# A change to a kernel

A Trainium2 kernel in raw Bass for eight cores. Each change is traced through the code before it is run; then its result is given, and at the end why.

## The inputs

From the reference program:

~~~python
D_MODEL = 1024
BATCH = 8
SEQ = 2048
DEPTH = 1
DEC_BATCH = 128
DEC_SEQ = 1
PAST_LEN = 16384
MIX = D_MODEL
POOL_WIDTH = MIX // 2
POOL_WINDOWS = (2, 4, 8, 16)
POOL_GROUPS = len(POOL_WINDOWS)
POOL_GROUP_W = POOL_WIDTH // POOL_GROUPS
POOL_HIST = max(POOL_WINDOWS) - 1
CONV_CH = MIX - POOL_WIDTH
CONV_K = 31
CONV_HIST = CONV_K - 1
IN_COLS = POOL_WIDTH + 2 * CONV_CH
N_MEM = 256
MEM_HEADS = 4
MEM_HEAD_DIM = D_MODEL // MEM_HEADS
D_FF = -(-8 * D_MODEL // (3 * 256)) * 256
EPS = 1e-6
def setup_inputs(seed: int = 0) -> dict:
    key = jax.random.key(seed)
    ks = jax.random.split(key, 32)
    f32 = jnp.float32
    def nrm(k, shape, scale=1.0):
        return jax.random.normal(k, shape, f32) * scale
    def gain(k, shape):
        return 1.0 + 0.05 * jax.random.normal(k, shape, f32)
    return {
        "x_prompt": nrm(ks[0], (BATCH, SEQ, D_MODEL)),
        "x_sample": nrm(ks[1], (DEC_BATCH, DEC_SEQ, D_MODEL)),
        "mem_prompt": nrm(ks[2], (BATCH, N_MEM, D_MODEL)),
        "state_pool": nrm(ks[3], (DEPTH, DEC_BATCH, POOL_HIST, POOL_WIDTH)),
        "state_conv": nrm(ks[4], (DEPTH, DEC_BATCH, CONV_HIST, CONV_CH), 0.5),
        "cache_mem_k": nrm(ks[5], (DEPTH, DEC_BATCH, N_MEM, MEM_HEADS, MEM_HEAD_DIM)),
        "cache_mem_v": nrm(ks[6], (DEPTH, DEC_BATCH, N_MEM, MEM_HEADS, MEM_HEAD_DIM)),
        "g_mix": gain(ks[7], (DEPTH, D_MODEL)),
        "w_in": nrm(ks[8], (DEPTH, D_MODEL, IN_COLS), D_MODEL ** -0.5),
        "pool_map_w": nrm(ks[9], (DEPTH, POOL_GROUPS, POOL_GROUP_W, POOL_GROUP_W), POOL_GROUP_W ** -0.5),
        "pool_map_b": nrm(ks[10], (DEPTH, POOL_WIDTH), 0.02),
        "pool_scale": gain(ks[11], (DEPTH, POOL_WIDTH)),
        "conv_dw_w": nrm(ks[12], (DEPTH, CONV_K, CONV_CH), CONV_K ** -0.5),
        "conv_dw_b": nrm(ks[13], (DEPTH, CONV_CH), 0.02),
        "conv_ln_g": gain(ks[14], (DEPTH, CONV_CH)),
        "conv_ln_b": nrm(ks[15], (DEPTH, CONV_CH), 0.02),
        "w_out": nrm(ks[16], (DEPTH, MIX, D_MODEL), MIX ** -0.5),
        "g_attn": gain(ks[17], (DEPTH, D_MODEL)),
        "g_mem": gain(ks[18], (DEPTH, D_MODEL)),
        "w_q": nrm(ks[19], (DEPTH, D_MODEL, D_MODEL), D_MODEL ** -0.5),
        "w_k": nrm(ks[20], (DEPTH, D_MODEL, D_MODEL), D_MODEL ** -0.5),
        "w_v": nrm(ks[21], (DEPTH, D_MODEL, D_MODEL), D_MODEL ** -0.5),
        "w_o": nrm(ks[22], (DEPTH, D_MODEL, D_MODEL), D_MODEL ** -0.5),
        "g_ffn": gain(ks[23], (DEPTH, D_MODEL)),
        "w_gate": nrm(ks[24], (DEPTH, D_MODEL, D_FF), D_MODEL ** -0.5),
        "w_up": nrm(ks[25], (DEPTH, D_MODEL, D_FF), D_MODEL ** -0.5),
        "w_down": nrm(ks[26], (DEPTH, D_FF, D_MODEL), D_FF ** -0.5),
        "g_final": gain(ks[27], (D_MODEL,)),
    }
~~~

## The kernel

This version passes the check below. Parts that the changes do not touch are left out, as marked.

~~~python
from contextlib import ExitStack
import numpy as np
import concourse.bass as bass
import concourse.mybir as mybir
from concourse.bass_utils import run_bass_kernel_spmd
F32 = mybir.dt.float32
BF16 = mybir.dt.bfloat16
AF = mybir.ActivationFunctionType
ALU = mybir.AluOpType
AX = mybir.AxisListType
D = 1024
SEQ = 2048
# ... lines 13 to 39 left out
STAGE = {e: s for s, es in {
    "sample_sums": ("win_sp", "win_s", "ect", "ect_sum", "cy_s"),
    "softmax_stats": ("mx", "nb", "rc", "mx_s", "nb_s", "rc_s"),
    "norm_rstd": ("lnv", "rstd", "tln", "trs", "s_ln", "s_rstd"),
    "ln_steps": ("ln_mean", "ln_msq", "ln_var", "ln_sub"),
    "pool_head": ("head", "pooled_all"),
    "filled": ("onesf", "g0", "a0", "ones", "qz0", "pz0"),
# ... lines 47 to 56 left out
    def up(self, name, *key, by=1):
        stage = STAGE.get(name, name)
        if stage not in self.sem:
            self.sem[stage] = self.es.enter_context(self.nc.semaphore(stage))
        self.count[stage] = self.count.get(stage, 0) + by
        self.value[(name,) + key] = self.sem[stage], self.count[stage]
        return self.sem[stage], by
    def dma(self, name, *key):
        return self.up(name, *key, by=16)
    def at(self, *key):
        return (None, 1) if self.counting else self.value[key]
# ... lines 68 to 71 left out
        return lambda *a, **k: self
class Banks:
    def __init__(self):
        self.next, self.freed_by, self.of = 0, {}, {}
    def take(self, freed_by, skip=(), tag=None):
        while self.next in skip:
            self.next = (self.next + 1) % 8
        b = self.next
        self.next = (b + 1) % 8
        old = self.freed_by.get(b)
        self.freed_by[b] = freed_by
        self.of[tag or freed_by] = b
        return b, old
def hcol(t):
    return 16 if t == 4 else TILES[t][0]
def norm_cols(key):
    if key[0] == "mem":
        return 0, NMEM
    if key[0] == "n2":
        return ATT[key[1]], 512
    return TILES[key[1]]
NORMS = ([("n1", 0), ("n1", 1), ("n1", 2), ("mem", 0), ("n1", 3), ("n1", 4)] + [("n2", a) for a in range(4)]
         + [("n3", t) for t in FFN_TILES] + [("n4", t) for t in FFN_TILES])
NORM_BEFORE = {k: NORMS[i - 1] for i, k in enumerate(NORMS) if i}
FFN_STEPS = [(bk, t, j) for bk in range(NBK) for t in FFN_TILES for j in range(BLOCKS[bk][1])]
TILE_STEPS = [(bk, t) for bk in range(NBK) for t in FFN_TILES]
# ... lines 98 to 110 stand in the diff
P_BEFORE = {n: max([i for i in range(n) if p_slot(i) == p_slot(n)], default=None) for n in range(NU)}
def build_program():
    nc = bass.Bass("TRN2", target_bir_lowering=False)
    def din(name, shape):
        return nc.dram_tensor(name, list(shape), F32, kind="ExternalInput").ap()
    def dout(name, shape):
        return nc.dram_tensor(name, list(shape), F32, kind="ExternalOutput").ap()
    x_d = din("x", [128, 8, NT])
    mem_d = din("mem", [128, 8, NMEM])
    sp_d = din("sp", [128, 4, 15, NS])
    sc_d = din("sc", [128, 4, 30, NS])
    ck_d = din("ck", [NS, 128, 8, NMEM])
    cv_d = din("cv", [NS, 128, 2, D])
    w_in_d = din("w_in", [128, 12, 8, 128])
    wmap_d = din("wmap", [128, 4, 128])
    w_out_d = din("w_out", [128, 8, D])
    w_q_d = din("w_q", [128, 8, D])
    w_qt_d = din("w_qt", [128, 8, D])
    w_k_d = din("w_k", [128, 8, 8, 128])
    w_v_d = din("w_v", [128, 8, D])
    w_o_d = din("w_o", [128, 8, D])
    w_f_d = din("w_ffn", [22, 128, 3 * D])
    con_d = din("consts", [128, NCON])
    id_d = din("ident", [128, 128])
    y_d = dout("y", [128, 8, NT])
    pp_d = dout("pool_p", [128, 4, 15])
# ... lines 137 to 141 left out
    with ExitStack() as es:
# ... lines 143 to 157 left out
        onesf = buf(101264, 512, F32)
        wmap = buf(101776, 1024, BF16, "p (g d) -> p g d", g=4)
        F = 103168
# ... lines 161 to 177 left out
        mem = buf(F + 87528, 8192, F32, "p (k m) -> p k m", k=8)
# ... lines 179 to 182 left out
        sq = buf(F + 102400, 4096, F32, "p (i x) -> p i x", i=2)
# ... lines 184 to 220 left out
        def bank(i):
            return ps_t[:, i, :]
        def bank16(i):
            return ps_t[:, i, :].bitcast(BF16).rearrange("p (f t) -> p f t", f=8)
        def small(i):
            return ps_t[:, i, 0:128].rearrange("p (k b) -> p k b", k=8)
        def unit_cols(n):
            c0 = ATT[n // 4] + 128 * (n % 4)
            return slice(c0, c0 + 128)
        def j_loads():
            return [(bk, j) for bk, (j0, nj) in enumerate(BLOCKS) for j in range(nj)]
        banks_of = {}
        def B_(*key):
            return banks_of["of"][key]
        def tensor_program(e, S):
            banks = Banks()
            banks_of["of"] = banks.of
            skip = []
            def bank_for(*freed_by, tag=None):
                b, old = banks.take(freed_by, skip, tag)
                if old:
                    e.wait_ge(*S.at(*old))
                return b
            def group(out, pairs):
                n = len(pairs)
                for i, (l, r) in enumerate(pairs):
                    ins = e.matmul(out=out, lhsT=l, rhs=r, start=(i == 0), stop=(i == n - 1))
                return ins
# ... lines 249 to 254 stand in the diff
            def token_sums(at):
                key = ("n2", at)
                b = bank_for("tln", at)
                e.wait_ge(*S.at(adder(key), *key, 7))
                for u in range(4):
                    i = e.matmul(out=bank(b)[:, u:u + 1], lhsT=acc0[:, 128 * u:128 * u + 128], rhs=onesf[:, 0:1], start=True,
                                 stop=True)
                i.then_inc(*S.up("tsum", at))
            def w_in_pair(t, j):
                n, h0 = TILES[t][1], hcol(t)
                rhs = [H[:, k, h0:h0 + n] for k in range(8)]
                if t == 0:
                    e.wait_ge(*S.at("w_in%d" % j))
                b = bank_for("glu", t, j)
                for k in range(8):
                    if j == 0:
                        e.wait_ge(*S.at("h", "n1", t, k))
                    i = e.matmul(out=bank(b)[:, 0:n], lhsT=w_in[:, 2 * j, k, :], rhs=rhs[k], start=(k == 0), stop=(k == 7))
                i.then_inc(*S.up("v_ps", t, j))
                b = bank_for("gr" if late(t) else "sig", t, j)
                group(bank(b)[:, 0:n], [(w_in[:, 2 * j + 1, k, :], rhs[k]) for k in range(8)]).then_inc(*S.up("g_ps", t, j))
            def w_in_a(t):
                n, h0 = TILES[t][1], hcol(t)
                for j in range(4):
                    if t == 0 and j % 2 == 0:
                        e.wait_ge(*S.at("w_in%d" % (4 + j // 2)))
# ... lines 281 to 283 left out
            def pool_map(q):
                for t in QT[q]:
                    n, h0 = TILES[t][1], hcol(t)
                    for g in range(4):
# ... lines 288 to 292 left out
                        e.wait_ge(*S.at("pooled", q, g))
# ... lines 294 to 327 left out
            def memory_rows(js, w, name, ready):
                for j in js:
                    if j % 2 == 0 and name == "k":
                        e.wait_ge(*S.at("w_k%d" % (j // 2)))
                    if j == 0:
                        if name == "v":
                            e.wait_ge(*S.at(ready))
                        e.wait_ge(*S.at("h", "mem", 0, 7))
# ... lines 336 to 338 left out
            def fold_k():
                e.wait_ge(*S.at("w_qt"))
                e.wait_ge(*S.at("KT", 7))
                for d in range(8):
                    for half in range(2):
                        b = bank_for(("Ma", "Mv")[half], d)
                        for hh in range(2):
                            h = 2 * half + hh
                            i = group(bank(b)[:, 256 * hh:256 * hh + 256],
                                      [(w_qt[:, 2 * h + ec, d * 128:(d + 1) * 128], KT[:, 2 * h + ec, :]) for ec in range(2)])
                        i.then_inc(*S.up("M_ps", d, half))
# ... lines 350 to 399 left out
                b = bank_for("pz")
                e.wait_ge(*S.at("p_s"))
                for mc in range(2):
                    i = e.transpose(out=bank16(b)[:, mc, :], in_=p_s[:, mc * 128:mc * 128 + 128], identity=idb)
                i.then_inc(*S.up("ts_ps"))
            def sample_values(k):
                if k == 0:
                    e.wait_ge(*S.at("pz"))
                e.wait_ge(*S.at("kv%d" % ((NS + k) % 3), NS + k))
                vb = ring[:, (NS + k) % 3, :].rearrange("p (c n) -> p c n", c=2)
                for mc in range(2):
                    for h in range(4):
                        i = e.matmul(out=bank(7)[32 * h:32 * h + 16, 256:512], lhsT=pz[:, 2 * h + mc, 16 * k:16 * k + 16],
                                     rhs=vb[:, mc, h * 256:h * 256 + 256], start=(k == 0 and mc == 0),
                                     stop=(k == NS - 1 and mc == 1), skip_group_check=True)
                i.then_inc(*S.up("kv_used", NS + k))
            def sample_o_turn():
                b = bank_for("oT")
                e.wait_ge(*S.at("o_s"))
                for c in range(2):
                    i = e.transpose(out=bank16(b)[:, c, :], in_=o_s[:, c * 128:c * 128 + 128], identity=idb)
                i.then_inc(*S.up("to_ps"))
            def sample_out():
                b = bank_for("xs")
                e.wait_ge(*S.at("oT"))
                for d in range(8):
# ... lines 426 to 444 stand in the diff
            norm_sum(("mem", 0))
            conv(0)
            norm_sum(("n1", 3))
            w_in_a(2)
            ln_sums(0)
            ln_sums(1)
            for j in range(4):
                w_in_pair(3, j)
            pool_map(0)
            conv(1)
            w_out_part(0, range(8))
            w_out_part(1, range(8))
            ln_sums(2)
            w_in_a(3)
            norm_sum(("n1", 4))
            pool_map(1)
            w_in_pair(4, 0)
            w_in_pair(4, 1)
            conv(2)
            w_in_pair(4, 2)
            w_in_pair(4, 3)
            ln_sums(3)
            w_out_part(2, range(8))
            w_in_a(4)
            pool_map(2)
            b = bank_for("s_rstd")
            e.wait_ge(*S.at("s_acc"))
            e.matmul(out=bank(b)[:, 0:NS], lhsT=onesf, rhs=ss[:, 8, :], start=True, stop=True).then_inc(*S.up("s_sum"))
            conv(3)
            w_out_part(3, range(8))
# ... lines 475 to 482 stand in the diff
            e.wait_ge(*S.at("h2s"))
            for j in range(8):
                i = group(small(b)[:, j, :], [(w_q[:, k, j * 128:(j + 1) * 128], H[:, k, 0:NS]) for k in range(8)])
            i.then_inc(*S.up("q_ps"))
            for n in range(NU):
                scores(n)
                if n == 0:
                    skip.append(7)
                    banks_of["before_samples"] = banks.freed_by[7]
                if n % 4 == 2 and n >= 6:
                    values((n - 6) // 4)
                if n >= 2:
                    turn(n - 2)
                if n == 1:
                    token_sums(1)
                if n == 4:
                    token_sums(2)
                if n == 6:
                    token_sums(3)
                if n == 2:
                    memory_rows(range(8), lambda k, j: w_v[:, k, j * 128:(j + 1) * 128], "v", "w_v")
                if n == 4:
                    fold_v()
                if n == 10 or n == 14:
                    norm_sum(("n3", 2 if n == 10 else 3))
                if n >= 2:
# ... lines 509 to 533 left out
            for bk, (j0, nj) in enumerate(BLOCKS):
                for t in FFN_TILES:
                    for j in range(nj):
# ... lines 537 to 542 left out
                        if bk == NBK - 1 and j == 0 and t in (4, 1, 0):
                            norm_sum(("n4", FFN_TILES[FFN_TILES.index(t) - 2]))
                        if j == 0 and pending:
                            down(*pending)
                        if bk == 0 and t == 2 and j == 3:
                            norm_sum(("n3", 4))
                        if bk == 0 and t == 3 and j == 1:
                            norm_sum(("n3", 1))
                        if bk == 0:
                            if t == 2 and j >= 2:
                                sample_values(j - 2)
                            if t == 3:
                                sample_values(4 + j)
                            if t == 4 and j < 3:
                                sample_values(10 + 2 * j)
                                sample_values(11 + 2 * j)
                            if t == 4 and j == 4:
                                sample_o_turn()
                            if t == 4 and j == 5:
                                sample_out()
                                skip.clear()
                                banks.freed_by[7] = ("o_s",)
                            if t == 1 and j == 1:
                                norm_sum(("n3", 0))
                    pending = (bk, t, i_tile)
                    i_tile += 1
            down(*pending)
            norm_sum(("n4", 1))
            norm_sum(("n4", 0))
        def scalar_program(e, S):
            def squares(key, k0, k1, ready):
                c0, n = norm_cols(key)
                src = mem if key[0] == "mem" else X
                for k in range(k0, k1):
                    if k == 0:
# ... lines 578 to 584 stand in the diff
            def norm_rstd(key):
                n = norm_cols(key)[1]
                r, s = acc[acc_of(key)][:, 0:n], bank(B_("lnv", *key))[:, 0:n]
                if key[0] == "n1" and late(key[1]):
# ... lines 589 to 595 stand in the diff
                e.activation(out=r, in_=r, func=AF.Exp, scale=-0.5).then_inc(*S.up("rstd", *key))
            def sigmoid(t, j):
                n = TILES[t][1]
                i = GATES.index((t, j))
                if late(t):
                    e.wait_ge(*S.at("gr", t, j))
                    e.activation(out=sg[:, i % 2, 0:n], in_=sg[:, i % 2, 0:n], func=AF.Sigmoid).then_inc(*S.up("sig", t, j))
                else:
                    e.wait_ge(*S.at("g_ps", t, j))
                    e.wait_ge(*S.at("glu", *GATES[i - 2]))
                    e.activation(out=sg[:, i % 2, 0:n], in_=bank(B_("sig", t, j))[:, 0:n], func=AF.Sigmoid).then_inc(
                        *S.up("sig", t, j))
            def a_copies(t):
                c0, n, o = PROMPT[t]
                for j in range(4):
                    e.wait_ge(*S.at("a_ps", t, j))
                    src = bank(B_("a_sb", t, j))
                    if j == 0:
                        e.wait_ge(*S.at("a_halo", Q_OF[t]))
                    e.activation(out=a[:, j, 15 + o:15 + o + n], in_=src[:, c0:c0 + n], func=AF.Copy).then_inc(
                        *S.up("a_sb", t, j))
            def conv_copy(q):
                for c in range(4):
                    e.wait_ge(*S.at("conv_ps", q, c))
                    src = bank(B_("cyv", QT[q][-1], c))
                    if q == 0 and c == 0:
                        e.wait_ge(*S.at("h", "mem", 0, 7))
# ... lines 623 to 672 left out
            def token_rstd(at):
                r = rs16[:, 4 * at:4 * at + 4]
                e.wait_ge(*S.at("tsum", at))
                e.activation(out=r, in_=bank(B_("tln", at))[:, 0:4], func=AF.Ln, scale=1.0 / D, bias=epsc).then_inc(
                    *S.up("tln", at))
                e.wait_ge(*S.at("tln", at))
                e.activation(out=r, in_=r, func=AF.Exp, scale=-0.5, bias=col(C_L16)).then_inc(*S.up("trs", at))
# ... lines 680 to 697 left out
            squares(("n1", 0), 0, 8, [("x0",)])
            norm_rstd(("n1", 0))
            squares(("n1", 1), 0, 8, [("x1",)])
            sigmoid(0, 0)
            norm_rstd(("n1", 1))
            sigmoid(0, 1)
            for i in range(2, 8):
                sigmoid(*GATES[i])
            squares(("n1", 2), 0, 8, [("x2",)])
            norm_rstd(("n1", 2))
            sigmoid(2, 0)
            sigmoid(2, 1)
            sigmoid(2, 2)
            squares(("mem", 0), 0, 8, [("mem",)])
            sigmoid(2, 3)
            norm_rstd(("mem", 0))
            squares(("n1", 3), 0, 8, [("x3",)])
            conv_copy(0)
            norm_rstd(("n1", 3))
            conv_sample()
            ln_squares(0)
            ln_squares(1)
            sigmoid(3, 0)
            ln_rstd(0)
            ln_rstd(1)
            sigmoid(3, 1)
            ln_silu(0)
            sigmoid(3, 2)
            ln_silu(1)
            sigmoid(3, 3)
            mapped(0)
            mapped(1)
            conv_copy(1)
            ln_squares(2)
            squares(("n1", 4), 0, 8, [("x4",)])
            ln_rstd(2)
            a_copies(3)
            norm_rstd(("n1", 4))
            ln_silu(2)
            mapped(2)
            sigmoid(4, 0)
            sigmoid(4, 1)
            conv_copy(2)
            ln_squares(3)
            sigmoid(4, 2)
            sigmoid(4, 3)
            e.wait_ge(*S.at("xo", 0, 7))
            e.activation(out=ss[:, 0:8, :], in_=X[:, :, 0:NS], func=AF.Square).then_inc(*S.up("s_sq"))
            ln_rstd(3)
            ln_silu(3)
            a_copies(4)
            mapped(3)
            e.wait_ge(*S.at("s_sum"))
            e.activation(out=ss[:, 9, :], in_=bank(B_("s_rstd"))[:, 0:NS], func=AF.Ln, scale=1.0 / D, bias=epsc).then_inc(
                *S.up("s_ln"))
            e.wait_ge(*S.at("s_ln"))
            e.activation(out=ss[:, 9, :], in_=ss[:, 9, :], func=AF.Exp, scale=-0.5).then_inc(*S.up("s_rstd"))
            conv_copy(3)
            ln_squares(4)
            squares(("n2", 0), 0, 4, [("xo", 2, 7)])
            ln_rstd(4)
            memory_copy(range(4), "k", kst, "kv_store")
            ln_silu(4)
# ... lines 761 to 767 stand in the diff
                e.wait_ge(*S.at("M_ps", d, 0))
# ... lines 769 to 774 stand in the diff
                exps(n)
                if n >= 2:
                    turned(n - 2)
                if n < 4:
                    squares(("n2", 2), 2 * n, 2 * n + 2, [("xo", 4, 7)])
                if n == 2:
                    token_rstd(1)
                    memory_copy(range(8), "v", vst, "kv_store")
                if n == 4:
                    token_rstd(2)
                    for i8 in range(8):
                        e.wait_ge(*S.at("N_ps", i8, 0))
                        e.activation(out=N[:, i8, 0:512], in_=bank(B_("Na", i8)), func=AF.Copy).then_inc(*S.up("Na", i8))
                if n in (4, 5):
                    squares(("n2", 3), 4 * n - 16, 4 * n - 12, [("xo", 0, 7), ("xo", 1, 7)])
                if n == 6:
                    token_rstd(3)
                for t, n0 in ((2, 7), (3, 11)):
                    if n in (n0, n0 + 1):
                        squares(("n3", t), 4 * (n - n0), 4 * (n - n0) + 4, [("xa", t - 2, 7)])
                    if n == n0 + 3:
                        norm_rstd(("n3", t))
                if n == 15:
                    squares(("n3", 4), 0, 4, [("xa", 2, 7)])
            e.wait_ge(*S.at("nb_s"))
            e.activation(out=p_s, in_=bank(7)[:, 0:256], func=AF.Exp, scale=0.0625, bias=st_s[:, 1:2],
                         accum_out=st_s[:, 2:3]).then_inc(*S.up("ex_s"))
            turned(14)
            for bk, (j0, nj) in enumerate(BLOCKS):
                for i, t in enumerate(FFN_TILES):
                    n = TILES[t][1]
                    for j in range(nj):
                        e.wait_ge(*S.at("gate_ps", bk, t, j))
                        i_step = FFN_STEPS.index((bk, t, j))
# ... lines 809 to 812 left out
                        if bk == 0:
# ... lines 814 to 818 left out
                            if t == 2 and j == 3:
                                norm_rstd(("n3", 4))
                            if t == 2 and j in (4, 5):
                                squares(("n3", 1), 4 * j - 16, 4 * j - 12, [("xa", 3, 7)])
                            if t == 3 and j == 1:
                                norm_rstd(("n3", 1))
# ... lines 825 to 829 left out
                            if t == 1 and j == 1:
                                norm_rstd(("n3", 0))
                        if bk == NBK - 1 and i >= 1 and j >= 1:
                            squares(("n4", FFN_TILES[i - 1]), 2 * j - 2, 2 * j, [("xf", bk, FFN_TILES[i - 1], 7)])
                        if bk == NBK - 1 and i >= 2 and j == 0:
                            norm_rstd(("n4", FFN_TILES[i - 2]))
            squares(("n4", 0), 0, 8, [("xf", NBK - 1, 0, 7)])
            norm_rstd(("n4", 1))
            norm_rstd(("n4", 0))
        def chunk_adds(e, S, key, k1, k2):
            n, name, t = norm_cols(key)[1], adder(key), acc[acc_of(key)]
            for k in range(k1, k2):
                if k == 1:
                    before = acc_before(key)
                    if before:
                        if before[0] == "n2":
                            e.wait_ge(*S.at("tsum", before[1]))
                        elif before[0] == "n1" and late(before[1]):
                            e.wait_ge(*S.at("sum", *before))
                        else:
                            e.wait_ge(*S.at("h", *before, 7))
                else:
                    e.wait_ge(*S.at(name, *key, k - 1))
                e.wait_ge(*S.at("sq", *key, k))
                e.tensor_tensor(out=t[:, 0:n], in0=sq[:, 0, 0:n] if k == 1 else t[:, 0:n], in1=sq[:, k % 2, 0:n],
                                op=ALU.add).then_inc(*S.up(name, *key, k))
        def vector_program(e, S):
            def norm_rows(key, gain, dst, src=None):
# ... lines 858 to 860 left out
                for k in range(8):
                    e.scalar_tensor_tensor(out=dst(k), in0=src[:, k, c0:c0 + n], scalar=col(gain + k),
                                           in1=acc[acc_of(key)][:, 0:n], op0=ALU.mult, op1=ALU.mult).then_inc(
                        *S.up("h", *key, k))
            def h_late(t):
                c0, n = TILES[t]
                e.wait_ge(*S.at("x%d" % t))
                for k in range(8):
                    e.tensor_scalar(out=H[:, k, c0:c0 + n], in0=X[:, k, c0:c0 + n], scalar1=col(C_GMIX + k), scalar2=None,
                                    op0=ALU.mult).then_inc(*S.up("h", "n1", t, k))
# ... lines 871 to 875 left out
            def gate(t, j):
                n, i = TILES[t][1], GATES.index((t, j))
                e.wait_ge(*S.at("g_ps", t, j))
                if j == 0:
                    e.wait_ge(*S.at("rstd", "n1", t))
# ... lines 881 to 900 left out
            def h1(t):
                h0, n = hcol(t), TILES[t][1]
                if t == 4:
                    e.wait_ge(*S.at("o_ps", 1, 7))
                norm_rows(("n1", t), C_GMIX, lambda k: H[:, k, h0:h0 + n])
# ... lines 906 to 912 left out
            def final(t):
                c0, n = TILES[t]
                norm_rows(("n4", t), C_GFIN, lambda k: X[:, k, c0:c0 + n])
            def glu(t, j):
# ... lines 917 to 920 left out
                s = sg[:, GATES.index((t, j)) % 2, :]
# ... lines 922 to 939 left out
            def pooled(q):
                h0 = 16 if q == 0 else hcol(QT[q][0])
                e.wait_ge(*S.at("a_ps", QT[q][-1], 3))
                for g in range(4):
                    w = POOL_W[g]
                    e.wait_ge(*S.at("win", q, g))
                    src, x = pt[:, WIN_AT[g], :], a[:, g, :]
                    e.scalar_tensor_tensor(out=H[:, g, h0:h0 + 512], in0=src[:, 15:527], scalar=1.0 / w, in1=x[:, 15:527],
                                           op0=ALU.mult, op1=ALU.subtract).then_inc(
                        *S.up("pooled" if q else "pooled_all", q, g))
                    if q == 0:
                        if g:
                            e.wait_ge(*S.at("pooled", 0, g - 1))
                        e.tensor_tensor(out=hd, in0=src[:, 15:31], in1=col(C_IC + 16 * g, 16), op=ALU.mult).then_inc(
                            *S.up("head", g))
                        e.wait_ge(*S.at("head", g))
                        e.wait_ge(*S.at("pooled_all", 0, g))
                        e.tensor_tensor(out=H[:, g, 16:32], in0=hd, in1=x[:, 15:31], op=ALU.subtract).then_inc(
                            *S.up("pooled", 0, g))
# ... lines 959 to 1030 left out
                e.wait_ge(*S.at("mx", n, 1))
                e.wait_ge(*S.at("trs", n // 4))
                e.tensor_scalar(out=stat[:, i, 1, :], in0=stat[:, i, 0, :], scalar1=rs16[:, n:n + 1], scalar2=-1.0,
                                op0=ALU.mult, op1=ALU.mult).then_inc(*S.up("nb", n))
            def probabilities(n):
                i = n % 3
                e.wait_ge(*S.at("ex", n, 3))
                e.reciprocal(out=stat[:, i, 3, :], in_=stat[:, i, 2, :]).then_inc(*S.up("rc", n))
                e.wait_ge(*S.at("rc", n))
                for h in range(4):
                    p = pr[p_slot(n)][:, h * 256:(h + 1) * 256]
                    e.tensor_scalar(out=p, in0=p, scalar1=stat[:, i, 3, h:h + 1], scalar2=None, op0=ALU.mult).then_inc(
                        *S.up("prob", n, h))
            def sample_softmax():
                e.wait_ge(*S.at("kv_used", NS - 1))
                e.tensor_reduce(out=st_s[:, 0:1], in_=bank(7)[:, 0:256], axis=AX.X, op=ALU.max).then_inc(*S.up("mx_s"))
                e.wait_ge(*S.at("mx_s"))
                e.tensor_scalar(out=st_s[:, 1:2], in0=st_s[:, 0:1], scalar1=-0.0625, scalar2=None, op0=ALU.mult).then_inc(
                    *S.up("nb_s"))
                e.wait_ge(*S.at("ex_s"))
                e.reciprocal(out=st_s[:, 3:4], in_=st_s[:, 2:3]).then_inc(*S.up("rc_s"))
                e.wait_ge(*S.at("rc_s"))
                e.tensor_scalar(out=p_s, in0=p_s, scalar1=st_s[:, 3:4], scalar2=None, op0=ALU.mult).then_inc(*S.up("p_s"))
            e.wait_ge(*S.at("con"))
            e.tensor_tensor(out=diag.rearrange("p g k j -> p (g k) j"),
                            in0=col(C_WS, 128).unsqueeze(2).to_broadcast([128, 128, 32]),
# ... lines 1057 to 1065 stand in the diff
                glu(*GATES[i - 1])
            glu(1, 3)
            h_late(2)
            chunk_adds(e, S, ("n1", 2), 1, 8)
            gate(2, 0)
# ... lines 1071 to 1085 stand in the diff
            ln_stats(1)
            ln_centre(1)
            glu(3, 0)
            ln_scale(0)
            glu(3, 1)
            ln_scale(1)
            glu(3, 2)
            glu(3, 3)
            out_adds(0, range(4))
# ... lines 1095 to 1106 stand in the diff
            pooled(2)
            glu(4, 3)
            out_adds(2, range(4))
            ln_stats(3)
            ln_centre(3)
            ln_scale(3)
            out_adds(2, range(4, 8))
            e.wait_ge(*S.at("s_sq"))
            e.tensor_reduce(out=ss[:, 8, :], in_=ss[:, 0:8, :].rearrange("p k b -> p b k"), axis=AX.X, op=ALU.add).then_inc(
                *S.up("s_acc"))
            h2(0, [("xo", 2, 7)])
            e.wait_ge(*S.at("s_rstd"))
            e.tensor_tensor(out=ss[:, 0:8, :], in0=X[:, :, 0:NS], in1=ss[:, 9, :].unsqueeze(1).to_broadcast([128, 8, NS]),
                            op=ALU.mult).then_inc(*S.up("s_scaled"))
            e.wait_ge(*S.at("s_scaled"))
# ... lines 1122 to 1130 stand in the diff
            h2(1, [("xo", 3, 7)])
            e.wait_ge(*S.at("pp"))
            for d in range(8):
                e.wait_ge(*S.at("M_ps", d, 1))
                e.tensor_copy(out=M[:, d, 512:1024], in_=bank(B_("Mv", d))).then_inc(*S.up("Mv", d))
            out_adds(4, range(8))
            e.wait_ge(*S.at("q_ps"))
            e.wait_ge(*S.at("qz0"))
            e.tensor_copy(out=qz[:, :, 0:256:17], in_=small(B_("qz"))).then_inc(*S.up("qz"))
            for n in range(NU):
                maxima(n)
                if n >= 1:
                    probabilities(n - 1)
                if n == 0:
                    h2(3, [("o_ps", 4, 7)])
                if n == 1:
                    e.wait_ge(*S.at(*banks_of["before_samples"]))
                    e.memset(bank(7), 0.0).then_inc(*S.up("bank7"))
                if n == 2:
                    memory_cast(range(8), "v", vst, VT)
                if n == 4:
                    for i8 in range(8):
                        e.wait_ge(*S.at("N_ps", i8, 1))
                        e.tensor_copy(out=N[:, i8, 512:1024], in_=bank(B_("Nv", i8))).then_inc(*S.up("Nv", i8))
                if n == 5:
                    h2(2, [("v_ps", 7), ("ln_ps", 4, 1)])
# ... lines 1157 to 1163 left out
            for i_step, (bk, t, j) in enumerate(FFN_STEPS):
                n = TILES[t][1]
                i_tile = 5 * bk + FFN_TILES.index(t)
# ... lines 1167 to 1181 left out
                if bk == NBK - 1 and j == 0 and t in (4, 1, 0):
                    final(FFN_TILES[FFN_TILES.index(t) - 2])
                if j == 0 and pending:
                    ffn_adds(*pending)
                if bk == NBK - 1 and j >= 1 and t != 2:
                    chunk_adds(e, S, ("n4", FFN_TILES[FFN_TILES.index(t) - 1]), max(2 * j - 2, 1), 2 * j)
# ... lines 1188 to 1204 left out
            chunk_adds(e, S, ("n4", 0), 1, 8)
            final(1)
            final(0)
        def gpsimd_program(e, S):
            def windows(q):
                for g in range(4):
# ... lines 1211 to 1221 left out
                    while sh < w:
# ... lines 1223 to 1226 left out
                        if sh == 2:
                            e.wait_ge(*S.at("pooled", q, g - 1))
# ... lines 1229 to 1233 left out
            def a_halo(q):
                e.wait_ge(*S.at("pooled", q - 1, 3))
# ... lines 1236 to 1268 left out
                                    ).then_inc(*S.up("cy_s", c))
            def adds(key, k1, k2):
                chunk_adds(e, S, key, k1, k2)
            def load_kv(i):
                if i >= 3:
                    e.wait_ge(*S.at("kv_used", i - 3))
                src = ck_d[i] if i < NS else cv_d[i - NS]
                e.dma_start(out=ring[:, i % 3, :], in_=src.rearrange("p c n -> p (c n)")).then_inc(*S.dma("kv%d" % (i % 3), i))
            def load_j(bk, j):
                if bk >= 2:
                    e.wait_ge(*S.at("d_ps", bk - 2, 0, 7))
                e.dma_start(out=wj[bk % 2][j], in_=w_f_d[BLOCKS[bk][0] + j]).then_inc(*S.dma("wj%d%d" % (bk % 2, j), bk))
            def load_w_in(i):
                e.dma_start(out=w_in[:, 2 * i:2 * i + 2], in_=w_in_d[:, 2 * i:2 * i + 2]).then_inc(*S.dma("w_in%d" % i))
            load_w_in(0)
            e.memset(onesf, 1.0).then_inc(*S.up("onesf"))
            e.memset(G, 0.0).then_inc(*S.up("g0"))
            e.memset(a[:, :, 0:15], 0.0).then_inc(*S.up("a0"))
            e.memset(ones, 1.0).then_inc(*S.up("ones"))
            e.wait_ge(*S.at("x0"))
            load_w_in(1)
            e.wait_ge(*S.at("w_in0"))
            load_w_in(2)
            e.wait_ge(*S.at("w_in1"))
            load_w_in(3)
            e.wait_ge(*S.at("w_in3"))
# ... lines 1295 to 1300 stand in the diff
            e.dma_start(out=w_out, in_=w_out_d).then_inc(*S.dma("w_out"))
            sample_windows()
            windows(0)
            a_halo(1)
            windows(1)
            a_halo(2)
            windows(2)
            for i in range(4):
                e.wait_ge(*S.at("g_ps", 4, i))
# ... lines 1310 to 1318 stand in the diff
            e.memset(qz, 0.0).then_inc(*S.up("qz0"))
            e.wait_ge(*S.at("conv_ps", 3, 3))
            e.dma_start(out=w_qt, in_=w_qt_d).then_inc(*S.dma("w_qt"))
            adds(("n2", 0), 4, 8)
            e.wait_ge(*S.at("mixb", 4, 3))
            e.wait_ge(*S.at("pooled", 3, 3))
            e.dma_start(out=w_v, in_=w_v_d).then_inc(*S.dma("w_v"))
            adds(("n2", 1), 1, 8)
            e.wait_ge(*S.at("q_ps"))
            e.dma_start(out=w_o, in_=w_o_d).then_inc(*S.dma("w_o"))
            e.wait_ge(*S.at("o_ps", 4, 7))
            for i in range(3):
                load_kv(i)
            for n in range(NU):
                if n < 4:
                    adds(("n2", 2), max(2 * n, 1), 2 * n + 2)
                if n == 3:
                    e.wait_ge(*S.at("v_ps", 7))
                    load_j(0, 0)
                    load_j(0, 1)
                    for i in range(4):
                        e.wait_ge(*S.at("kv_store%d" % i, "v", 4 + i))
                    e.wait_ge(*S.at("VT", 7))
                    e.memset(pz, 0.0).then_inc(*S.up("pz0"))
                if n in (4, 5):
                    adds(("n2", 3), max(4 * n - 16, 1), 4 * n - 12)
                for t, n0 in ((2, 7), (3, 11)):
                    if n in (n0, n0 + 1):
                        adds(("n3", t), max(4 * (n - n0), 1), 4 * (n - n0) + 4)
                if n >= 2:
                    load_kv(n + 1)
                if n == 15:
# ... lines 1351 to 1353 left out
                    adds(("n3", 4), 1, 4)
            load_kv(17)
            load_kv(18)
            adds(("n3", 4), 4, 8)
# ... lines 1358 to 1362 left out
            adds(("n3", 1), 1, 8)
# ... lines 1364 to 1373 left out
            adds(("n3", 0), 1, 8)
# ... lines 1375 to 1377 left out
        def sync_program(e, S):
# ... lines 1379 to 1401 left out
            e.dma_start(out=mem, in_=mem_d).then_inc(*S.dma("mem"))
# ... lines 1403 to 1428 left out
            for t in FFN_TILES:
                c0, n = TILES[t]
                e.wait_ge(*S.at("h", "n4", t, 3))
                e.dma_start(out=y_d[:, 0:4, c0:c0 + n], in_=X[:, 0:4, c0:c0 + n]).then_inc(*S.dma("y_store"))
                e.wait_ge(*S.at("h", "n4", t, 7))
# ... lines 1434 to 1469 left out
def _prep(x_prompt, x_sample, mem_prompt, state_pool, state_conv, cache_mem_k, cache_mem_v,
# ... lines 1471 to 1506 left out
    for c in (range(NCORES) if cores is None else cores):
# ... lines 1508 to 1510 left out
        m["mem"] = _rows(f(mem_prompt[c]).T)
# ... lines 1512 to 1540 left out
~~~

## The check

Each version is built for the chip and then run in the instruction-level simulator with its race detector on. The run must end, and the outputs must be finite and agree with the reference within bounds. A version can fail by a data race, a semaphore race, a deadlock, NaN or inf, wrong values, a read of memory that it has not written, or a refusal by the build. The simulator fills memory that was never written with NaN and refuses most reads of bytes that still belong to an earlier tile.

## Change 1, to the kernel above

~~~diff
--- before.py
+++ after.py
@@ -98,13 +98,15 @@
 GATES = [(0, 0), (0, 1), (1, 0), (1, 1), (0, 2), (1, 2), (0, 3), (1, 3)] + [(t, j) for t in (2, 3, 4) for j in range(4)]
 WIN_AT = (0, 0, 1, 1)
 def adder(key):
-    return "addv" if key[0] in ("n1", "mem", "n4") else "addg"
+    if key in (("n1", 0), ("n1", 1)):
+        return "sums"
+    return "addv" if key[0] in ("n1", "n4") else "addg"
 def late(t):
     return t <= 2
 def acc_of(key):
     return 1 if key == ("n4", 0) else 2 if key[0] == "mem" else 0
 def acc_before(key):
-    before = [k for k in NORMS[:NORMS.index(key)] if acc_of(k) == acc_of(key)]
+    before = [k for k in NORMS[:NORMS.index(key)] if acc_of(k) == acc_of(key) and adder(k) != "sums"]
     return before[-1] if before else None
 def p_slot(n):
     return n % 2 if n < 4 else (2, 0, 1)[(n - 4) % 3]
@@ -249,6 +251,12 @@
             def norm_sum(key):
                 n = norm_cols(key)[1]
                 b = bank_for("lnv", *key)
+                if adder(key) == "sums":
+                    for k in range(8):
+                        e.wait_ge(*S.at("sq", *key, k))
+                        e.matmul(out=bank(b)[:, 0:n], lhsT=onesf, rhs=sq[:, k % 2, 0:n], start=(k == 0), stop=(k == 7)).then_inc(
+                            *S.up("sums", *key, k))
+                    return
                 e.wait_ge(*S.at(adder(key), *key, 7))
                 e.matmul(out=bank(b)[:, 0:n], lhsT=onesf, rhs=acc[acc_of(key)][:, 0:n], start=True, stop=True).then_inc(
                     *S.up("sum", *key))
@@ -426,19 +434,19 @@
                     i = group(small(b)[:, d, :], [(w_o[:, i8, d * 128:(d + 1) * 128],
                                                    oT[:, i8 % 2, 32 * (i8 // 2):32 * (i8 // 2) + 16]) for i8 in range(8)])
                 i.then_inc(*S.up("xs_ps"))
-            w_in_pair(0, 0)
             e.wait_ge(*S.at("onesf"))
             norm_sum(("n1", 0))
+            w_in_pair(0, 0)
             w_in_pair(0, 1)
+            norm_sum(("n1", 1))
             w_in_pair(1, 0)
-            norm_sum(("n1", 1))
             w_in_pair(1, 1)
             for j in (2, 3):
                 w_in_pair(0, j)
                 w_in_pair(1, j)
             for j in range(4):
                 w_in_pair(2, j)
-                if j == 0:
+                if j == 2:
                     norm_sum(("n1", 2))
             w_in_a(0)
             w_in_a(1)
@@ -475,8 +483,8 @@
             ln_sums(4)
             memory_rows(range(8), lambda k, j: w_k[:, j, k, :], "k", None)
             pool_map(3)
+            fold_k()
             token_sums(0)
-            fold_k()
             w_out_part(4, range(8))
             b = bank_for("qz")
             e.wait_ge(*S.at("w_q"))
@@ -578,7 +586,7 @@
                         for r in ready:
                             e.wait_ge(*S.at(*r))
                     if k >= 2:
-                        e.wait_ge(*S.at(adder(key), *key, max(k - 2, 1)))
+                        e.wait_ge(*S.at(adder(key), *key, k - 2 if adder(key) == "sums" else max(k - 2, 1)))
                     elif key in NORM_BEFORE:
                         e.wait_ge(*S.at(adder(NORM_BEFORE[key]), *NORM_BEFORE[key], 7))
                     e.activation(out=sq[:, k % 2, 0:n], in_=src[:, k, c0:c0 + n], func=AF.Square).then_inc(*S.up("sq", *key, k))
@@ -589,7 +597,10 @@
                     r = late_scale[key[1]]
                     if key[1] == 2:
                         s = s.rearrange("p (i x) -> p i x", i=2)
-                e.wait_ge(*S.at("sum", *key))
+                if adder(key) == "sums":
+                    e.wait_ge(*S.at("sums", *key, 7))
+                else:
+                    e.wait_ge(*S.at("sum", *key))
                 e.activation(out=r, in_=s, func=AF.Ln, scale=1.0 / D, bias=epsc).then_inc(
                     *S.up("lnv", *key))
                 e.wait_ge(*S.at("lnv", *key))
@@ -761,7 +772,6 @@
             memory_copy(range(4, 8), "k", kst, "kv_store")
             squares(("n2", 0), 4, 8, [])
             mapped(4)
-            token_rstd(0)
             e.wait_ge(*S.at("pp"))
             e.wait_ge(*S.at("pooled", 3, 3))
             for d in range(8):
@@ -769,6 +779,7 @@
                 e.activation(out=M[:, d, 0:512], in_=bank(B_("Ma", d)), func=AF.Copy).then_inc(*S.up("Ma", d))
                 if d % 2:
                     squares(("n2", 1), d - 1, d + 1, [("xo", 3, 7)])
+            token_rstd(0)
             e.wait_ge(*S.at("cp"))
             e.wait_ge(*S.at("h2s"))
             for n in range(NU):
@@ -1057,9 +1068,7 @@
                             in1=col(C_MASK, 32).unsqueeze(1).to_broadcast([128, 128, 32]), op=ALU.mult).then_inc(*S.up("diag"))
             e.tensor_tensor(out=pbs, in0=col(C_PB, 4), in1=col(C_PS, 4), op=ALU.mult).then_inc(*S.up("pbs"))
             h_late(0)
-            chunk_adds(e, S, ("n1", 0), 1, 8)
             h_late(1)
-            chunk_adds(e, S, ("n1", 1), 1, 8)
             gate(0, 0)
             for i in range(1, 8):
                 gate(*GATES[i])
@@ -1071,15 +1080,14 @@
             for j in range(1, 4):
                 gate(2, j)
                 glu(2, j - 1)
-            chunk_adds(e, S, ("mem", 0), 1, 8)
             glu(2, 3)
             a_late(0)
             norm_rows(("mem", 0), C_GMEM, lambda k: mnt[:, k // 2, k % 2, :], src=mem)
             a_late(1)
             chunk_adds(e, S, ("n1", 3), 1, 8)
+            h1(3)
             pooled(0)
             a_late(2)
-            h1(3)
             pooled_sample()
             ln_stats(0)
             ln_centre(0)
@@ -1095,12 +1103,12 @@
             chunk_adds(e, S, ("n1", 4), 1, 4)
             out_adds(0, range(4, 8))
             chunk_adds(e, S, ("n1", 4), 4, 8)
-            pooled(1)
             out_adds(1, range(8))
             ln_stats(2)
             ln_centre(2)
             ln_scale(2)
             h1(4)
+            pooled(1)
             glu(4, 0)
             glu(4, 1)
             glu(4, 2)
@@ -1122,9 +1130,9 @@
             e.tensor_tensor(out=H[:, :, 0:NS], in0=ss[:, 0:8, :], in1=col(C_GATT, 8).unsqueeze(2).to_broadcast([128, 8, NS]),
                             op=ALU.mult).then_inc(*S.up("h2s"))
             out_adds(3, range(8))
-            pooled(3)
             ln_stats(4)
             ln_centre(4)
+            pooled(3)
             memory_cast(range(4), "k", kst, KT)
             ln_scale(4)
             memory_cast(range(4, 8), "k", kst, KT)
@@ -1295,6 +1303,7 @@
             load_w_in(4)
             load_w_in(5)
             sample_conv()
+            adds(("mem", 0), 1, 8)
             e.wait_ge(*S.at("w_in5"))
             e.dma_start(out=wmap, in_=wmap_d).then_inc(*S.dma("wmap"))
             e.dma_start(out=idb, in_=id_d).then_inc(*S.dma("idb"))
@@ -1310,9 +1319,9 @@
                 e.dma_start(out=w_k[:, 2 * i:2 * i + 2], in_=w_k_d[:, 2 * i:2 * i + 2]).then_inc(*S.dma("w_k%d" % i))
             a_halo(3)
             windows(3)
+            adds(("n2", 0), 1, 4)
             e.wait_ge(*S.at("k_ps", 7))
             e.dma_start(out=w_q, in_=w_q_d).then_inc(*S.dma("w_q"))
-            adds(("n2", 0), 1, 4)
             for i in range(4):
                 e.wait_ge(*S.at("kv_store%d" % i, "k", 4 + i))
             e.wait_ge(*S.at("KT", 7))
~~~

### Trace

1. Hunks, in the diff's order.
 - `adder`: ("n1",0) and ("n1",1) become "sums". ("mem",0) moves from "addv" to "addg". `acc_before` skips "sums" keys.
 - `norm_sum`: eight accumulating matmuls of `sq[:, k % 2]` into the "lnv" bank, each incrementing "sums".
 - PE order: `norm_sum(("n1",0))` goes before pair (0,0), `norm_sum(("n1",1))` before pair (1,0), and `norm_sum(("n1",2))` after pair (2,2).
 - PE: `fold_k()` goes before `token_sums(0)`.
 - `squares`: the back wait is k-2 for "sums". `norm_rstd` waits on "sums" 7.
 - ACT: `token_rstd(0)` goes after the M copies.
 - DVE: three `chunk_adds` calls are removed. `h1(3)` goes before `pooled(0)`, `pooled(1)` after `h1(4)`, and `pooled(3)` after `ln_centre(4)`.
 - Pool: `adds(("mem",0),1,8)` follows `sample_conv()`. `adds(("n2",0),1,4)` goes before the `w_q` load.

2. "sums" operands. `onesf` is 512 bytes of F32, so 128 columns. `sq` is 4096 bytes split in two, so 512 F32 columns. Both are SBUF float32, and the output is one bank of at most 512 columns. `start=(k == 0)` and `stop=(k == 7)` bracket eight consecutive PE matmuls, so no other group enters that bank meanwhile. The wait on "onesf" stands before the first call. Legal.

3. Is `sq` overwritten too early? At k=2, ACT waits on sums 0, the matmul that read slot 0. At k=7 it waits on sums 5, which read slot 1. For ("n1",1), k=0 and k=1 wait on `S.at(adder(NORM_BEFORE[key]), *NORM_BEFORE[key], 7)`, which is sums 7 of ("n1",0). ("n1",2) likewise waits for sums 7 of ("n1",1). The PSUM read waits on sums 7. Closed.

4. `acc[0]` after the skip. For ("n1",2) `acc_before` gives None. The two earlier keys no longer write `acc[0]`: their sum is in PSUM, and their result goes to `late_scale` because `late(t)` holds. ("n1",3) still waits on "sum" of ("n1",2). Closed. The placement of `acc[2]` is in omitted lines.

5. Banks at the start, taken in order: lnv0=0; pair (0,0)=1,2; (0,1)=3,4; lnv1=5; (1,0)=6,7; (1,1)=0,1; (0,2)=2,3; (1,2)=4,5; (0,3)=6,7; (1,3)=0,1; (2,0)=2,3; (2,1)=4,5; (2,2)=6,7; lnv2=0; (2,3)=1,2.
 Does delaying lnv2 block anything? Pairs (2,0) to (2,2) need banks freed by the gates and glus of (0,2), (1,2) and (0,3), all ahead of `gate(2, 0)` on DVE. Lnv2 needs `glu(1, 3)`, also ahead. `gate(2, 0)` waits for rstd of ("n1",2), which follows lnv2; pair (2,3) needs bank 2 from `glu(2,0)`, after that. No cycle.

6. `adds(("mem",0),1,8)` on Pool. ACT's squares of mem come after `sigmoid(2, 2)`. All `w_in` loads are issued before Pool reaches these adds, so the PE pairs can proceed. `wmap` is issued later but is first used in `pool_map(0)`, after `norm_sum(("mem",0))`. Operands are SBUF. The waits inside `sample_conv` are left out; nothing printed closes a cycle.

7. `h1(3)` before `pooled(0)`. Rstd of ("n1",3) on ACT follows `conv_copy(0)`, which needs PE `conv(0)` and the mem rows of DVE. Both precede `h1(3)`. Lnv of mem takes bank 3, conv(0) takes 4 to 7 if it takes four banks, and the next lnv takes bank 0; these were `w_in_a` banks freed by `a_late(0)` and `a_late(1)`, also earlier on DVE. No cycle from the printed lines.

8. `pooled(1)` after `h1(4)`. The DVE order becomes `out_adds(1, range(8))`, `ln_stats(2)`, `ln_centre(2)`, `ln_scale(2)`, `h1(4)`, `pooled(1)`. Does anything ahead of `h1(4)` depend on `pooled(1)`?
 - `h1(4)` calls `norm_rows(("n1", 4), ...)`, which multiplies by `acc[0]` as rewritten by `norm_rstd(("n1", 4))`. Its wait line is omitted (858 to 860), but without that wait the read would race with ACT.
 - ACT order: `ln_rstd(2)`, `a_copies(3)`, `norm_rstd(("n1", 4))`.
 - `a_copies(3)` at j=0 runs `e.wait_ge(*S.at("a_halo", Q_OF[t]))`.
 - Pool's `a_halo(q)` begins `e.wait_ge(*S.at("pooled", q - 1, 3))`.

9. Which quarter is tile 3? The tables are omitted, so the calls must decide. There are five tiles and four quarters. DVE runs `a_late(0)` and `a_late(1)` before `pooled(0)`, then `a_late(2)`; ACT runs `mapped(0)` and `mapped(1)` together after `pool_map(0)`, then `mapped(2)`, `mapped(3)`, `mapped(4)` singly. So the quarters are (0,1), (2), (3), (4), and `Q_OF[3]` is 2.
 `a_halo(2)` therefore waits for pooled(1,3). The cycle is: ACT `a_copies(3)` → Pool `a_halo(2)` → DVE `pooled(1)` → behind `h1(4)` → rstd ("n1",4) → ACT, behind `a_copies(3)`. Both ACT and DVE issue in order; the Trainium skill's TensorE page calls their queues strict FIFO. The four waits never resolve. Before the diff, `pooled(1)` stood ahead of `out_adds(1, ...)`, which broke the ring.

10. `fold_k()` before `token_sums(0)`. `fold_k` takes sixteen banks in the order Ma 0, Mv 0, ... Ma 7, Mv 7, with `skip` still empty. The seventeenth take, for `token_sums(0)`, lands on the bank used by the ninth, so it waits for ("Ma",4).
 On ACT the M loop at d=3 calls `squares(("n2", 1), 2, 4, ...)`. Its k=2 waits for addg ("n2",1) 1. Pool's `chunk_adds` at k=1 waits `e.wait_ge(*S.at("tsum", before[1]))`, with `before` equal to ("n2",0), so tsum 0.
 Tsum 0 comes from `token_sums(0)`, which waits for Ma 4. ACT issues Ma 4 at d=4, after the blocked square. This is a second ring: ACT → Pool → PE → ACT, formed wholly from printed lines.

11. Remaining places. `pooled(3)` after `ln_centre(4)`: `windows(3)` waits for pooled(3, g-1), so `adds(("n2",0),1,4)` waits for DVE to pass `ln_centre(4)`. `ln_squares(4)` is ahead of `squares(("n2", 0), 0, 4, ...)` on ACT, so `ln_sums(4)` can run; the waits inside `ln_centre` are omitted. The adds moved ahead of `w_q` no longer wait for k_ps, which adds no ring.

12. Weighing. The "sums" rewrite itself closes. Two rings of waits remain, each independent of timing. The first met is `a_copies(3)` against `h1(4)` and `pooled(1)`; it rests on the quarter table inferred in step 9 and one omitted rstd wait. The second, tsum 0 against Ma 4, needs no omitted line and would stop the run even if the first did not. The forecast is a deadlock.

Verdict before the run: it deadlocks (chance of passing: 2 in 100).

### Result

The version deadlocked.

~~~text
DeadlockException: Deadlock detected!
simulate(): machine quiescent with 5 timeline(s) still parked — deadlock:
  Core 0: DVE waits for ACT, ACT waits for PL, PL waits for DVE.
  Core 0: DVE is stuck at I-7985 (EventSemaphore, just before kernel.py:873): norm_rstd (Sem122) is 10 and must be >= 12. ACT I-6586 (Activation, kernel.py:604) would add 1, but comes 9 instructions after I-6577, where ACT is stuck; 31 more instructions would add to it.
  Core 0: ACT is stuck at I-6577 (EventSemaphore, just before kernel.py:626): a_halo (Sem191) is 1 and must be >= 2. PL I-9611 (TensorCopy, kernel.py:1244) would add 1, but comes 21 instructions after I-9590, where PL is stuck; 1 more instruction would add to it.
  Core 0: PL is stuck at I-9590 (EventSemaphore, just before kernel.py:1239): pooled (Sem154) is 4 and must be >= 5. DVE I-7996 (TensorScalarPtr, kernel.py:958) would add 1, but comes 11 instructions after I-7985, where DVE is stuck; 11 more instructions would add to it.
  Core 0: SP is stuck at I-10049 (EventSemaphore, just before kernel.py:1398): glu (Sem148) is 16 and must be >= 18. DVE I-8009 (TensorTensor, kernel.py:949) would add 1, but comes 24 instructions after I-7985, where DVE is stuck; 3 more instructions would add to it.
  Core 0: PE is stuck at I-1044 (EventSemaphore, just before kernel.py:302): pooled (Sem154) is 4 and must be >= 5. DVE I-7996 (TensorScalarPtr, kernel.py:958) would add 1, but comes 11 instructions after I-7985, where DVE is stuck; 11 more instructions would add to it.
~~~

## Trying a fix

Step 9 found this ring: norm_rstd 10 of 12, a_halo 1 of 2, pooled 4 of 5; Pool waits in `windows(1)`, before `a_halo(2)`. `pooled(1)` must precede `h1(4)`. Step 10's ring needs `token_sums(0)` before `fold_k()`, hence `token_rstd(0)` before the M copies, since ("Mv", 3) reuses its bank.

~~~diff
--- before.py
+++ after.py
@@ -484,6 +484,6 @@
             memory_rows(range(8), lambda k, j: w_k[:, j, k, :], "k", None)
             pool_map(3)
+            token_sums(0)
             fold_k()
-            token_sums(0)
             w_out_part(4, range(8))
             b = bank_for("qz")
@@ -773,4 +773,5 @@
             squares(("n2", 0), 4, 8, [])
             mapped(4)
+            token_rstd(0)
             e.wait_ge(*S.at("pp"))
             e.wait_ge(*S.at("pooled", 3, 3))
@@ -780,5 +781,4 @@
                 if d % 2:
                     squares(("n2", 1), d - 1, d + 1, [("xo", 3, 7)])
-            token_rstd(0)
             e.wait_ge(*S.at("cp"))
             e.wait_ge(*S.at("h2s"))
@@ -1108,6 +1108,6 @@
             ln_centre(2)
             ln_scale(2)
+            pooled(1)
             h1(4)
-            pooled(1)
             glu(4, 0)
             glu(4, 1)
~~~

DVE already reached `h1(4)` in the failed run, so nothing ahead of it needs `pooled(1)`; running that call there releases Pool, then ACT. Tsum 0 and tln 0 now come before the M copies, as in the passing kernel. The remaining risk is `pooled(3)` behind `ln_centre(4)`, whose waits are left out, and the earlier ("n2", 0) adds. Both probably close, so a pass is likely. Chance of passing: 86 in 100.

The patched version passed the check.

The run confirms that the patched version ends with agreeing outputs; it was not run on a chip. The patch cures the fault. "must precede" is false: `norm_rstd(("n1", 4))` ahead of `a_copies(3)` is another place. "Step 10's ring needs" is too strong as well: its ("n2", 1) squares could follow `token_rstd(0)`. Given up are the place of `pooled(1)` behind `h1(4)` and the `fold_k()` and `token_rstd(0)` moves; these hunks were not tested alone.

## Why change 1 failed

The rule comes from the code and the skill's queue order: an in-order queue must not park on a wait whose increment needs a later instruction of its own. In the kernel before the change ACT had the same order, but `pooled(1)` stood before `out_adds(1, range(8))`, so `windows(1)` and `a_halo(2)` could finish before `h1(4)`.

A chip would hang too (not run): the debugging page lists unsatisfiable semaphore waits as a cause of hangs.

The trace in hindsight. The forecast of the trace was right. Steps 8 and 9 decided it. Step 9 is incomplete in one place and false in another. "Pool `a_halo(2)` → DVE `pooled(1)`" is a true dependency, but Pool parks before it, in `windows(1)`, needing pooled count 5, whereas pooled(1,3) would be 8. "The four waits never resolve" is a false count: the ring has three waits, of DVE, ACT and Pool.

The result settles step 9's guessed quarter for tile 3 (a_halo must reach 2) and step 8's omitted rstd wait (12). Steps 4, 6, 7 and 11 also rested partly on left-out lines.

Step 10's second ring holds on recount: the seventeenth take reuses the ninth's bank, Ma 4. The failing run stopped before it, so no run showed it; the patched version does not have it.

To carry over. When a block is moved on one in-order engine queue, follow each wait now met earlier through the other engines' queues and check that none needs the work it overtook. Include waits inside earlier helpers on those queues, such as `windows(1)` ahead of `a_halo(2)`.
